# A change to a kernel

A Trainium2 kernel in raw Bass for eight cores. Each change is traced through the code before it is run; then its result is given, and at the end why.

## The inputs

From the reference program:

~~~python
D_MODEL = 1024
BATCH = 1
SEQ = 1024
DEPTH = 1
DEC_BATCH = 8
DEC_SEQ = 1
PAST_LEN = 1024
PAGE_SIZE = 128
HEAD_DIM = 64
W_MIX = D_MODEL
W_SB = W_MIX // 2
W_FOX = W_MIX - W_SB
H_SB = W_SB // HEAD_DIM
H_FOX = W_FOX // HEAD_DIM
N_HEADS = H_SB + H_FOX
D_FF = 4 * D_MODEL
N_META = 16
Q_BLOCK = 128
N_IN = 3 * W_SB + 3 * W_FOX + H_FOX
EPS = 1e-6
NEG = -1e30
FORGET_BIAS_INIT = 2.0
kernel_name = "hymba_stickbreaking_fox_decode_step"
_drawn_inputs = setup_inputs
def setup_inputs(seed: int = 0) -> dict:
    key = jax.random.key(seed)
    ks = jax.random.split(key, 24)
    n_pages = PAST_LEN // PAGE_SIZE
    n_used = DEC_BATCH * n_pages
    n_pool = n_used + (n_used + 3) // 4
    nrm = lambda k, shape, s=1.0: jax.random.normal(k, shape, jnp.float32) * s
    gain = lambda k, shape: 1.0 + nrm(k, shape, 0.05)
    page_table = jax.random.permutation(ks[5], n_pool)[:n_used].reshape(DEC_BATCH, n_pages).astype(jnp.int32)
    return {
        "x_prompt": nrm(ks[0], (BATCH, SEQ, D_MODEL)),
        "x_sample": nrm(ks[1], (DEC_BATCH, DEC_SEQ, D_MODEL)),
        "cache_k": nrm(ks[2], (DEPTH, n_pool, PAGE_SIZE, N_HEADS, HEAD_DIM)),
        "cache_v": nrm(ks[3], (DEPTH, n_pool, PAGE_SIZE, N_HEADS, HEAD_DIM)),
        "cache_logf": jax.nn.log_sigmoid(FORGET_BIAS_INIT + nrm(ks[4], (DEPTH, n_pool, PAGE_SIZE, H_FOX))),
        "page_table": page_table,
        "meta_tokens": nrm(ks[6], (N_META, D_MODEL)),
        "norm_attn": gain(ks[7], (DEPTH, D_MODEL)),
        "w_in": nrm(ks[8], (DEPTH, D_MODEL, N_IN), D_MODEL ** -0.5),
        "b_forget": FORGET_BIAS_INIT + nrm(ks[9], (DEPTH, H_FOX), 0.5),
        "q_norm": gain(ks[10], (DEPTH, HEAD_DIM)),
        "k_norm": gain(ks[11], (DEPTH, HEAD_DIM)),
        "out_norm_sb": gain(ks[12], (DEPTH, W_SB)),
        "out_norm_fox": gain(ks[13], (DEPTH, W_FOX)),
        "w_out": nrm(ks[14], (DEPTH, W_MIX, D_MODEL), W_MIX ** -0.5),
        "norm_mlp": gain(ks[15], (DEPTH, D_MODEL)),
        "w_up": nrm(ks[16], (DEPTH, D_MODEL, D_FF), D_MODEL ** -0.5),
        "w_down": nrm(ks[17], (DEPTH, D_FF, D_MODEL), D_FF ** -0.5),
    }
def setup_inputs(seed=0):
    import zlib
    import numpy as np
    out = dict(_drawn_inputs(seed))
    spreads = {}
    factors = {}
    for name, (base, spread) in spreads.items():
        noise = np.random.default_rng([zlib.crc32(name.encode()), seed]).standard_normal(out[name].shape)
        drawn = base * np.exp(spread * noise) if base else spread * noise
        out[name] = __import__('jax').numpy.asarray(drawn.astype(out[name].dtype))
    for name, factor in factors.items():
        out[name] = (out[name] * factor).astype(out[name].dtype)
    return out
~~~

## The kernel

This version passes the check below. Parts that the changes do not touch are left out, as marked.

~~~python
from contextlib import ExitStack
import numpy as np
import concourse.bass as bass
import concourse.mybir as mybir
from concourse.alu_op_type import AluOpType as ALU
F32 = mybir.dt.float32
F32R = mybir.dt.float32r
BF16 = mybir.dt.bfloat16
I32 = mybir.dt.int32
ACT = mybir.ActivationFunctionType
AX = mybir.AxisListType
CORES = 8
P = 128
D = 1024
KT = D // P
SEQ, META = 1024, 16
TP = META + SEQ
SAMPLE = TP
T = TP + 2
OWN = SEQ // CORES
NQ = OWN + 1
HD = 64
NH, H_FOX = 16, 8
PAIRS = NH // 2
SB_PAIRS = PAIRS // 2
GROUPS = 4
GW = D // GROUPS
NBLK = 9
PAGES, PAGE = 8, 128
FF = 4 * D
FT = FF // P
EPS = 1e-6
SCALE = HD ** -0.5
NEG = -1e30
BIG = float(2.0 ** 60)
CHUNKS = [(0, 348), (348, 696), (696, T)]
THIRD = 348
TZ = 3 * THIRD
RAW = 4
LATE = 16
RING = 4
CACHE = 6
LAST = 13
TILE = 32
TILES = P // TILE
Z_BANK, TURN_BANKS, OUT_BANK, JOB_BANKS = 0, (3, 7), 4, (5, 6)
WARM_BANK = 5
FRONT_BANKS = (0, 1, 2, 3, 4, 7)
FRONT_BLOCKS, ARRIVING = len(FRONT_BANKS), 5
GATED = GW + H_FOX
HALF = 4 * GATED
SUM_COL = GATED + 8
WARM_UP = 8
def first_query(block):
    return max(0, OWN - (P // CORES) * (block + 1))
TURN_FROM = first_query(3)
def key_jobs(p):
    return [("K", p, ci) for ci in range(len(CHUNKS))]
def norm_jobs(p):
    return [("N", p, ci) for ci in range(len(CHUNKS))]
def value_jobs(g, a, b):
    return [("V", g, blk) for blk in range(a, b)]
def out_jobs(*tiles):
    return [("O", i) for i in tiles]
FILL = {
# ... lines 66 to 83 left out
BEFORE_SCORES = {12: norm_jobs(7), 13: out_jobs(2)}
BEFORE_VALUES = {13: [("dec_shift",)] + out_jobs(3), 14: [("dec_pages", 1)], 15: out_jobs(7)}
JOBS = [(n, job) for n in sorted(FILL) for job in FILL[n] + BEFORE_SCORES.get(n, []) + BEFORE_VALUES.get(n, [])]
JOB = {job: i for i, (_, job) in enumerate(JOBS)}
BY_ACT = ("own_sum", "V", "q_sum", "N", "spread", "o_sum")
def emptied(job):
    act = job[0] in BY_ACT
    return sum((o[0] in BY_ACT) == act for _, o in JOBS[:JOB[job] + 1])
FIRST = [("x", 0), ("V", 0, 0), ("x", 1), ("x", 2), ("x", 3), ("V", 0, 1)] + [("x", k) for k in range(4, KT)]
STREAM = ([("q", 0), ("K", 0), ("q", 1), ("K", 1), ("q", 2),
# ... lines 94 to 96 left out
PLACE = {item: i for i, item in enumerate(STREAM)}
N_OUT = KT
LAG = 2
LATE_ORDER = [at for j in range(FT + LAG) for at in (("up", j), ("down", j - LAG)) if 0 <= at[1] < FT]
WEIGHTS = [item for item in STREAM if item[0] in "VKq"]
SPLITS = [("V", 0, 0), ("V", 0, 1)] + [s for s in STREAM if s[0] in "KV"]
SPLIT_AT = {-1: [("V", 0, 0), ("V", 0, 1), ("K", 0), ("K", 1)], 0: [("V", 1, 0), ("V", 1, 1)], 1: [("K", 2)], 3: [("K", 3)],
            4: [("V", 2, 0), ("V", 2, 1)], 5: [("K", 4)], 7: [("K", 5)], 8: [("V", 3, 0), ("V", 3, 1)], 9: [("K", 6)],
            11: [("K", 7)]}
EARLY_SPLITS = (3, 7)
assert [s for n in sorted(SPLIT_AT) for s in SPLIT_AT[n]] == SPLITS
SQUARES = 3
ACT_FRONT = [("hi", 0), ("square", 0), ("V", 0, 0), ("hi", 1), ("square", 1), ("hi", 2), ("square", 2), ("hi", 3), ("V", 0, 1),
             ("square", 3), ("hi", 4), ("square", 4), ("hi", 5), ("square", 5), ("hi", 6), ("hi", 7), ("square", 6), ("square", 7)]
DVE_FRONT = [("lo", 0), ("V", 0, 0), ("lo", 1), ("add", 1), ("lo", 2), ("add", 2), ("lo", 3), ("V", 0, 1), ("lo", 4), ("add", 3),
             ("lo", 5), ("add", 4), ("lo", 6), ("lo", 7), ("add", 5), ("add", 6), ("add", 7)]
def value_width(g):
    return GW if g else GATED
def split_place(b, item):
    at = item[2] * HALF if item[0] == "V" else 2 * HALF
    width = 4 * value_width(item[1]) if item[0] == "V" else D
    return slice(at, at + width)
def value_weights(b, g, k):
    at = k // 4 * HALF + k % 4 * value_width(g)
    return [b[n][:, at:at + value_width(g)] for n in ("w_hi", "w_lo")]
def split_source(b, item):
    if item[:2] == ("V", 0):
        return b["cache"][:, :, :].rearrange("p s n -> p (s n)")[:, item[2] * HALF:(item[2] + 1) * HALF]
    return b["raw"][:, PLACE[item] % RAW, 0:D]
def split_arrived(eng, s, item):
    if item[:2] == ("V", 0):
        eng.wait_ge(s["v0_in"][item[2]], 16)
    else:
        raw_ready(eng, s, PLACE[item])
def x_tile(b, k):
    if k < RAW:
        return b["raw"][:, k, :]
    return b["v"][:, :, :, :].rearrange("p g j n -> p (g j n)")[:, (k - RAW) * T:(k - RAW + 1) * T]
def second(b):
    return b["turned"][:, 1, :, :].rearrange("p j t -> p (j t)")[:, 0:T]
def square_of(b, k):
    if k % SQUARES == 2:
        return b["rstd"][:, :]
    if not k:
        return b["norm"][:, 0:T]
    return second(b) if k % SQUARES else b["w"][:, 0:T]
def split_count(item):
    return SPLITS.index(item) + 1
def split_before(item):
    if item[0] == "V":
        return JOB[("V", item[1] - 1, NBLK - 1)] + 1 if item[1] else 0
    return JOB[("K", item[1] - 1, len(CHUNKS) - 1)] + 1 if item[1] else 0
UNITS = [(which, half, page) for half in range(2) for which in "kv" for page in range(PAGES)]
KEY_PAGES_AT = {1: (0, [0, 1]), 2: (0, [2, 3]), 3: (0, [4]), 4: (0, [5]), 5: (0, [6, 7]), 10: (1, [0, 1]), 11: (1, [2, 3, 4]), 12: (1, [5, 6, 7])}
GATHERED_AT = {4: [("v", 0, 2), ("v", 0, 3)], 5: [("v", 0, 4)], 6: [("v", 0, 5), ("v", 0, 0)], 7: [("v", 0, 1), ("v", 0, 6), ("v", 0, 7)],
# ... lines 152 to 154 left out
def unit_slot(u):
    return u % CACHE if u < PAGES else u % PAGES
def unit_arrived(unit):
    u = UNITS.index(unit)
    return unit_slot(u), 16 * sum(unit_slot(o) == unit_slot(u) for o in range(u + 1))
def cache_slot(b, slot):
    if slot < CACHE:
        return b["cache"][:, slot, :]
    return b["a"][:, (slot - CACHE) * (D // 2):(slot - CACHE + 1) * (D // 2)]
def f(ap):
    return ap.bitcast(F32)
def bias_place(b, n):
    if n in (LAST, LAST + 2):
        return b["v"][:, 0, :, :].rearrange("p j n -> p (j n)")[:, 0:TZ]
    return b["decay"][:, :]
def page_logs(b):
    return b["o"][0:PAGES, :, :].rearrange("p k t -> p (k t)")[:, 0:PAGE * H_FOX]
def flat(ap):
    return ap.rearrange("p a b -> p (a b)")
class Memory:
    def __init__(self, nc, stack):
        self.nc, self.stack = nc, stack
    def buf(self, name, *shape, dtype=F32):
        return self.stack.enter_context(self.nc.sbuf_tensor("sb_" + name, [P, *shape], dtype))
    def sem(self, name):
        return self.stack.enter_context(self.nc.semaphore(name))
    def sems(self, name, n):
        return [self.sem(f"{name}{i}") for i in range(n)]
def decoder(nc, d):
    with ExitStack() as keep:
        m = Memory(nc, keep)
        ps = keep.enter_context(nc.psum_tensor("ps", [P, 8, 512], F32))
# ... lines 187 to 192 left out
                  v_out=m.sems("v_out", 2))
# ... lines 194 to 201 left out
def attention_phase(nc, d, b, s, m):
    b |= dict(
        w_hi=m.buf("w_hi", 2 * HALF + D, dtype=F32R), w_lo=m.buf("w_lo", 2 * HALF + D, dtype=F32R),
# ... lines 205 to 211 left out
        identb=m.buf("identb", P, dtype=BF16), gate_tok=m.buf("gate_tok", NBLK, H_FOX),
        rcol=m.buf("rcol", NBLK), rown=m.buf("rown", NQ), own_sq=m.buf("own_sq", NQ), q_sq=m.buf("q_sq", 2, NQ),
        qk_gain=m.buf("qk_gain", 2), bias=m.buf("bias", 1), lf_new=m.buf("lf_new", 1), own_col=m.buf("own_col", 1),
        page=m.buf("page", PAGES, dtype=I32), page_f=m.buf("page_f", PAGES), part_i=m.buf("part_i", 2, dtype=I32), page_id=m.buf("page_id", 1, dtype=I32),
        part=m.buf("part", 1), rows_f=m.buf("rows_f", 3, PAGES), rows=m.buf("rows", 2, PAGES, dtype=I32),
        lfp=m.buf("lfp", PAGES, H_FOX), mx=m.buf("mx", 2), nmx=m.buf("nmx", 2), den=m.buf("den", 2), rden=m.buf("rden", 2),
        dec_s=m.buf("dec_s", 2, PAGES, H_FOX), dec_sp=m.buf("dec_sp", PAGES, H_FOX), dec_t=m.buf("dec_t", PAGES + 1, H_FOX),
        dec_own=m.buf("dec_own", SB_PAIRS), dec_mx=m.buf("dec_mx", H_FOX), dec_m8=m.buf("dec_m8", 1),
        dec_m=m.buf("dec_m", H_FOX), after=m.buf("after", 2, PAGES, H_FOX), dec_den=m.buf("dec_den", 2, H_FOX), dec_rden=m.buf("dec_rden", H_FOX), new_w=m.buf("new_w", H_FOX), own_head=m.buf("own_head", H_FOX))
    b |= dict(o_sq=b["q"][:, 0:SB_PAIRS, :], on=b["q"][:, 0:SB_PAIRS, :])
    names = ("ones built filled copied x_sq x_hi x_lo summed gate_tok gate_proj h_own own_sq own_sum col_sums sums "
             "rstd rcol rown gate_biased gate_exp gate_cap gate_log gate decay_sum "
             "rows_out bias_in biased w_hi w_lo job act_empty dve_empty z e_done capped l_done softplus scanned x_done p_done "
             "mx nmx p_raw rden turn turn_act turn_dve pv o_moved q_sq q_norm q_done k_sq k_norm k_done ks_hi ks_lo "
             "qs_hi qs_lo own_in front_v front_moved ramp masks o_sq2 o_part o_root on "
             "rows cache_prod after dec_k dec_exp dec_cap dec_log "
             "dec_sp dec_w own_prod dec_mx dec_e dec_part dec_m dec_scaled dec_rden new_w on_fox").split()
    s |= {n: m.sem(n) for n in names}
    constants(nc, d, b, s)
    with nc.Block() as block:
        heads_sync(block, d, b, s)
        heads_pool(block, d, b, s)
        heads_scalar(block, b, s)
        heads_vector(block, b, s)
        heads_tensor(block, b, s)
def load_raw(sp, d, b, s, i):
    slot = i % RAW
    if STREAM[i][0] == "W":
        sp.dma_start(b["raw"][:, slot, 0:D], d["w_late"][STREAM[i][1]]).then_inc(s["raw_in"][slot], 16)
    else:
        sp.dma_start(b["raw"][:, slot, 0:D], d["w_first"][WEIGHTS.index(STREAM[i])]).then_inc(s["raw_in"][slot], 16)
def raw_ready(eng, s, i):
    eng.wait_ge(s["raw_in"][i % RAW], 16 * (i // RAW + 2))
def x_landed(s, k):
    return s["raw_in"][k] if k < RAW else s["x_in"][k - RAW]
def load_first(sp, d, b, s, item):
    if item[0] == "x":
        sp.dma_start(x_tile(b, item[1]), d["x_all"][item[1]]).then_inc(x_landed(s, item[1]), 16)
    else:
        sp.dma_start(split_source(b, item), d["w_v0"][item[2]]).then_inc(s["v0_in"][item[2]], 16)
N_LOADS, N_EARLY = 4, 3
def front_buffers(b):
    return b["a"][:, 0:KT * NQ], b["turned"][:, 0, :, :].rearrange("p j t -> p (j t)")[:, 0:TP], b["k"][:, 0:TP]
def warm_up(pe, b, times):
    for _ in range(times):
        pe.matmul(b["ps"][:, WARM_BANK, 0:P], b["ones"][:, :], b["ones"][:, :], start=True, stop=True)
def constants(nc, d, b, s):
    with nc.Block() as block:
        @block.sync
        def _(sp):
            sp.dma_start(b["gains"][:, :], d["gains"]).then_inc(s["first_loads"], 16)
            for item in FIRST[:N_EARLY]:
                load_first(sp, d, b, s, item)
        @block.gpsimd
        def _(pool):
            shapes = [(b["ident"][:, :], 0.0, 1, -1, ALU.not_equal, 1.0),
                      (b["ntri"][:, :], -1.0, 1, -1, ALU.is_ge, 0.0),
                      (b["later"][:, :], 1.0, 1, -1, ALU.is_gt, 0.0)]
            pool.iota(b["part_i"][:, 0:1], [[1, 1]], base=0, channel_multiplier=1).then_inc(s["built"], 1)
            for ap, start, _, _, _, _ in shapes:
                pool.memset(ap, start).then_inc(s["filled"], 1)
            pool.wait_ge(s["filled"], len(shapes))
            for ap, _, cm, step, op, fill in shapes:
                pool.affine_select(out=ap, in_=ap, compare_op=op, fill=fill, base=0, pattern=[[step, P]],
                                   channel_multiplier=cm).then_inc(s["built"], 1)
        @block.scalar
        def _(act):
            act.preload_act_table_set("natural_log_exp_and_others")
        @block.tensor
        def _(pe):
            pe.wait_ge(s["ones"], 1)
            warm_up(pe, b, WARM_UP)
        @block.vector
        def _(dve):
            dve.memset(b["ones"][:, :], 1.0).then_inc(s["ones"], 1)
            dve.memset(b["negones"][:, :], -1.0)
            dve.memset(b["one"][:, :], 1.0)
            dve.memset(b["eps"][:, :], EPS)
            dve.memset(b["blockones"][:, :], 0.0).then_inc(s["copied"], 1)
            dve.memset(b["decay"][:, TP:], NEG).then_inc(s["copied"], 1)
            dve.memset(b["own_head"][:, :], 0.0).then_inc(s["copied"], 1)
            dve.memset(b["norm"][:, T:], 0.0)
            dve.memset(f(b["ks"][:, :, T:]), 0.0)
            dve.wait_ge(s["copied"], 3)
            dve.memset(b["blockones"][0:HD, 0:HD], 1.0)
            dve.memset(b["blockones"][HD:P, HD:P], 1.0)
            dve.wait_ge(s["built"], 4)
            dve.tensor_copy(b["part"][:, :], b["part_i"][:, 0:1]).then_inc(s["copied"], 1)
            dve.tensor_copy(b["identb"][:, :], b["ident"][:, :])
            for tile in range(TILES):
                rows, at = slice(tile * TILE, (tile + 1) * TILE), tile * (TILE + H_FOX)
                dve.tensor_copy(b["own_head"][rows, :], b["ident"][rows, at:at + H_FOX])
def heads_sync(block, d, b, s):
    @block.sync
    def _(sp):
        for item in FIRST[N_EARLY:]:
            load_first(sp, d, b, s, item)
        sp.dma_start(b["page_id"][0:PAGES, :], d["pages"].rearrange("(p o) -> p o", o=1)).then_inc(s["id_in"], 16)
        sp.dma_start(b["page"][:, :], d["pages"].partition_broadcast(P)).then_inc(s["loads"], 16)
        sp.dma_start(b["own_col"][:, :], d["own_col"]).then_inc(s["loads"], 16)
        sp.dma_start(b["x_own"][:, :, :], d["x_own"]).then_inc(s["own_in"], 16)
        sp.dma_start(b["qk_gain"][:, :], d["qk_gain"]).then_inc(s["loads"], 16)
        sp.dma_start(b["bias"][0:H_FOX, :], d["b_forget"]).then_inc(s["loads"], 16)
        for i in range(len(STREAM)):
            before = STREAM[i - RAW] if i >= RAW else ("x", i)
            if before[0] == "x":
                sp.wait_ge(s["x_lo"], before[1] + 1)
                sp.wait_ge(s["x_sq"], before[1] + 1)
            elif before[0] == "q":
                sp.wait_ge(s["job"], JOB[before] + 1)
            elif before[0] == "W":
                sp.wait_ge(s["job"], JOB[("O", 2 * before[1] + 1)] + 1)
            else:
                sp.wait_ge(s["w_lo"], split_count(before))
            load_raw(sp, d, b, s, i)
            if STREAM[i] == ("W", RAW - 1):
                sp.wait_ge(s["job"], JOB[("K", PAIRS - 1, len(CHUNKS) - 1)] + 1)
            for late in range(*LATE_AT.get(STREAM[i], (0, 0))):
                load_late(sp, d, b, s, late)
LATE_AT = {("W", RAW - 1): (0, 6), ("W", 5): (6, 10), ("W", 6): (10, 12), ("W", 7): (12, LATE)}
def late_tile(b, i):
    return b["late"][:, i % LATE * D:(i % LATE + 1) * D]
def load_late(sp, d, b, s, i):
    sp.dma_start(late_tile(b, i), d["w_late"][N_OUT + i]).then_inc(s["late_in"][i % LATE], 16)
def heads_pool(block, d, b, s):
    @block.gpsimd
    def _(pool):
        def gather(u):
            which, half, page = UNITS[u]
            slot, _ = unit_arrived(UNITS[u])
            earlier = [o for o in range(u) if unit_slot(o) == slot]
            if half and which == "k":
                pool.wait_ge(s["job"], JOB[("dec_out", 0)] + 1)
            elif earlier:
                pool.wait_ge(s["dec_k"], half * PAGES + UNITS[earlier[-1]][2] + 1)
            elif slot >= CACHE:
                pool.wait_ge(s["scanned"], NH // 2)
            pool.indirect_dma_start(
                cache_slot(b, slot), None, d["cache_k" if which == "k" else "cache_v"],
                bass.IndirectOffsetOnAxis(ap=b["rows"][:, half, page:page + 1], axis=0)).then_inc(
                    s["cache_in"][slot], 16)
        def bias(n):
            place = bias_place(b, n)
            if n == NH // 2:
                pool.wait_ge(s["rows_out"], 16)
            elif n == LAST:
                pool.wait_ge(s["pv"], LAST - 1)
                pool.wait_ge(s["v_out"][0], 64)
                pool.memset(place[:, TP:], NEG)
            elif n == LAST + 1:
                pool.wait_ge(s["mx"], LAST - NH // 2)
            else:
                pool.wait_ge(s["mx"], n - NH // 2 - (n == LAST + 2))
            pool.dma_start(place[:, 0:TP], d["decay_rows"][n - NH // 2].partition_broadcast(P)).then_inc(s["bias_in"], 16)
            pool.wait_ge(s["bias_in"], 16 * (n - NH // 2 + 1))
            pool.tensor_tensor(place[:, 0:TP], place[:, 0:TP], b["mask_fox"][:, 0:TP], ALU.add).then_inc(s["biased"], 1)
        def keys_out(p):
            if p < SB_PAIRS:
                pool.wait_ge(s["dve_empty"], emptied(("K", p, 2)))
            else:
                pool.wait_ge(s["k_done"], p - SB_PAIRS + 1)
            pool.dma_start(d["k_out"][p], b["k"][:, 0:SAMPLE + 1]).then_inc(s["k_out"], 16)
        def values_out(g):
            pool.wait_ge(s["act_empty"], emptied(("V", g, NBLK - 1)))
            pool.dma_start(d["v_out"][g, 0:SEQ].rearrange("(j p) n -> p j n", p=P), b["v"][:, g % 2, 0:NBLK - 1, :]
                           ).then_inc(s["v_out"][g % 2], 16)
            pool.dma_start(d["v_out"][g, SEQ:], b["v"][0:META + 1, g % 2, NBLK - 1, :]).then_inc(s["v_out"][g % 2], 16)
        _, ramp, _ = front_buffers(b)
        pool.wait_ge(s["id_in"], 16)
        pool.indirect_dma_start(page_logs(b), None, d["cache_logf"],
                                bass.IndirectOffsetOnAxis(ap=b["page_id"][0:PAGES, :], axis=0)).then_inc(s["lf_in"], 16)
        pool.iota(ramp.bitcast(I32), [[1, TP]], base=0, channel_multiplier=0).then_inc(s["built"], 1)
        pool.wait_ge(s["w_lo"], split_count(("V", 0, 1)))
        pool.wait_ge(s["rows"], 1)
        for u in range(CACHE):
            gather(u)
        pool.wait_ge(s["gate"], 1)
        pool.dma_start(d["nl_out"], second(b)[0:H_FOX, 0:SAMPLE + 1]).then_inc(s["nl_out"], 16)
        pool.wait_ge(s["decay_sum"], 1)
        pool.dma_start(d["decay_rows"], b["decay"][0:H_FOX, 0:TP]).then_inc(s["rows_out"], 16)
        values_out(0)
        keys_out(0)
        for n in range(NH):
            if n == 2:
                bias(NH // 2)
            elif NH // 2 <= n < LAST:
                bias(n + 1)
            if n % 2 == 0 and n < 6:
                keys_out(n // 2 + 1)
            if n == 3:
                gather(CACHE)
                gather(CACHE + 1)
            for which, half, page in GATHERED_AT.get(n, ()):
                gather(UNITS.index((which, half, page)))
            if n % 2 == 1 and 7 <= n < 14:
                keys_out(n // 2 + 1)
            if n in (3, 7, 11):
                values_out(n // 4 + 1)
            if n in (12, 13):
                bias(n + 2)
        pool.wait_ge(s["nl_out"], 16)
        pool.wait_ge(s["k_out"], 16 * PAIRS)
        for i in range(2):
            pool.wait_ge(s["v_out"][i], 32 * GROUPS // 2)
def thirds(x):
    return x[:, 0:TZ].rearrange("p (c n) -> p c n", n=THIRD)
def row_sums(psf):
    return psf[:, 0:T]
def column_sums(ps):
    return ps[:, FRONT_BANKS[0], SUM_COL:SUM_COL + NBLK]
def front_values(ps, blk):
    return ps[:, FRONT_BANKS[blk], 0:GATED]
def heads_scalar(block, b, s):
    ps, psf = b["ps"], b["psf"]
    gain, eps, one = b["gains"], b["eps"], b["one"]
    own_sq, _, _ = front_buffers(b)
    @block.scalar
    def _(act):
        def split_high(item):
            split_arrived(act, s, item)
            if split_before(item):
                act.wait_ge(s["job"], split_before(item))
            act.activation(b["w_hi"][:, split_place(b, item)], split_source(b, item), ACT.Copy).then_inc(s["w_hi"], 1)
        def gate_columns(blk, rows, bank):
            act.activation(b["gate_tok"][0:rows, blk, :], bank[0:rows, GW:GATED], ACT.Copy, scale=b["rcol"][0:rows, blk:blk + 1])
        def empty(job):
# ... lines 438 to 441 left out
            if kind == "own_sum":
                act.activation(b["rown"][:, :], bank[:, 0:NQ], ACT.Ln, scale=1.0 / D, bias=eps[:, :]
                               ).then_inc(s["act_empty"], 1)
                act.wait_ge(s["act_empty"], emptied(job))
                act.activation(b["rown"][:, :], b["rown"][:, :], ACT.Exp, scale=-0.5).then_inc(s["rown"], 1)
            elif kind == "V":
                _, g, blk = job
                rows = P if blk < NBLK - 1 else T - SEQ
                if blk == 0 and g >= 2:
                    act.wait_ge(s["pv"], 4 * (g - 1))
                    act.wait_ge(s["v_out"][g % 2], 32 * (g // 2))
                if not g:
                    gate_columns(blk, rows, bank)
                act.activation(b["v"][0:rows, g % 2, blk, :], bank[0:rows, 0:GW], ACT.Copy,
                               scale=b["rcol"][0:rows, blk:blk + 1]).then_inc(s["act_empty"], 1)
            elif kind == "q_sum":
                act.activation(flat(b["q_sq"][:, :, :]), bank[:, 0:2 * NQ], ACT.Ln, scale=1.0 / HD, bias=eps[:, :]
                               ).then_inc(s["act_empty"], 1)
            elif kind == "N":
                t0, t1 = CHUNKS[job[2]]
                act.activation(b["norm"][:, t0:t1], bank[:, 0:t1 - t0], ACT.Ln, scale=1.0 / HD, bias=eps[:, :]
                               ).then_inc(s["act_empty"], 1)
            elif kind == "o_sum":
                act.activation(b["o_root"][:, :], bank[:, 0:NQ], ACT.Ln, scale=2.0 / D, bias=eps[:, :]
                               ).then_inc(s["act_empty"], 1)
                act.wait_ge(s["act_empty"], emptied(job))
                act.activation(b["o_root"][:, :], b["o_root"][:, :], ACT.Exp, scale=-0.5).then_inc(s["o_root"], 1)
            elif kind == "spread":
                if job[1]:
                    act.wait_ge(s["dec_k"], PAGES)
                act.activation(b["q_spread"][:, :], bank, ACT.Copy).then_inc(s["act_empty"], 1)
        def queries_high(p, h):
            at, other = slice(h * HD, (h + 1) * HD), slice((1 - h) * HD, (2 - h) * HD)
            act.activation(b["qs"][at, h, 0, :], b["q"][at, p, 0:OWN], ACT.Copy).then_inc(s["qs_hi"], 1)
            act.activation(b["qs"][other, h, 0, :], b["q"][at, p, 0:OWN], ACT.Copy).then_inc(s["qs_hi"], 1)
        def own_keys_high(p, h):
            at = slice(h * HD, (h + 1) * HD)
            if h == 0:
                keys_ready(p)
            act.activation(b["ks"][at, h, 0:T], b["k"][at, :], ACT.Copy).then_inc(s["ks_hi"], 1)
        def keys_high(p, h):
            queries_high(p, h)
            own_keys_high(p, h)
        def root_keys(p):
            act.wait_ge(s["act_empty"], emptied(("N", p, len(CHUNKS) - 1)))
            act.activation(b["norm"][:, 0:T], b["norm"][:, 0:T], ACT.Exp, scale=-0.5).then_inc(s["k_norm"], 1)
        def weights_of(n):
            h = n % 2
            act.wait_ge(s["z"], n + 1)
            act.wait_ge(s["nmx"], n - 7)
            act.activation(b["w"][:, 0:TP], b["w"][:, 0:TP], ACT.Exp, bias=b["nmx"][:, h:h + 1],
                           accum_out=b["den"][:, h:h + 1]).then_inc(s["p_raw"], 1)
        def turned_low(n):
            if n == 1:
                act.wait_ge(s["nl_out"], 16)
            if n > 1:
                act.wait_ge(s["pv"], n // 2 * 2)
            act.wait_ge(s["turn"], 3 * n + 1)
            act.activation(b["turned"][:, n % 2, 0:4, TURN_FROM:], ps[:, TURN_BANKS[0], :].rearrange("p (j t) -> p j t", j=4)[:, :, TURN_FROM:],
                           ACT.Copy).then_inc(s["turn_act"], 1)
        def turned_tail(n):
            act.wait_ge(s["turn"], 3 * n + 3)
            act.activation(b["turned"][0:META, n % 2, NBLK - 1, :], ps[0:META, TURN_BANKS[0], 0:P], ACT.Copy
                           ).then_inc(s["turn_act"], 1)
        def out_moved(p):
            act.wait_ge(s["pv"], 2 * p + 2)
            act.activation(b["o"][:, p, 0:OWN], ps[:, OUT_BANK, 0:OWN], ACT.Copy).then_inc(s["o_moved"], 1)
        def queries_ready(p):
            if p >= SB_PAIRS:
                act.wait_ge(s["q_done"], (p - SB_PAIRS) // 2 + 1)
            else:
                act.wait_ge(s["dve_empty"], emptied(("q", p)))
        def keys_ready(p):
            if p >= SB_PAIRS:
                act.wait_ge(s["k_done"], p - SB_PAIRS + 1)
            else:
                act.wait_ge(s["dve_empty"], emptied(("K", p, 2)))
        def front_empty(blk):
            if blk >= ARRIVING:
                gate_columns(blk, P, front_values(ps, blk))
            act.activation(b["v"][:, 0, blk, :], front_values(ps, blk)[:, 0:GW], ACT.Copy, scale=b["rcol"][:, blk:blk + 1]
                           ).then_inc(s["front_moved"], 1)
# ... lines 524 to 539 left out
        act.wait_ge(s["col_sums"], 1)
        act.activation(b["rcol"][:, :], column_sums(ps), ACT.Ln, scale=1.0 / D, bias=eps[:, :]).then_inc(s["rcol"], 1)
        act.wait_ge(s["rcol"], 1)
        act.activation(b["rcol"][:, :], b["rcol"][:, :], ACT.Exp, scale=-0.5).then_inc(s["rcol"], 1)
# ... lines 544 to 555 left out
        act.wait_ge(s["sums"], 1)
        act.activation(b["rstd"][:, :], row_sums(psf), ACT.Ln, scale=1.0 / D, bias=eps[:, :]).then_inc(s["rstd"], 1)
        act.wait_ge(s["rstd"], 1)
        act.activation(b["rstd"][:, :], b["rstd"][:, :], ACT.Exp, scale=-0.5).then_inc(s["rstd"], 1)
# ... lines 560 to 563 left out
        act.activation(b["a"][0:H_FOX, 0:T], ps[0:H_FOX, 0:3, :].rearrange("p b n -> p (b n)")[:, 0:T], ACT.Identity,
                       bias=b["bias"][0:H_FOX, :]).then_inc(s["gate_biased"], 1)
        act.wait_ge(s["gate_biased"], 1)
        act.activation(b["w"][0:H_FOX, 0:T], b["a"][0:H_FOX, 0:T], ACT.Exp, scale=-1.0).then_inc(s["gate_exp"], 1)
        act.wait_ge(s["gate_cap"], 1)
        act.activation(b["w"][0:H_FOX, 0:T], b["w"][0:H_FOX, 0:T], ACT.Ln, bias=one[0:H_FOX, :]).then_inc(s["gate_log"], 1)
        queries_ready(0)
        keys_high(0, 0)
        split_high(SPLIT_AT[-1][3])
        keys_high(0, 1)
        for n in range(LAST):
# ... lines 575 to 577 left out
            if not fox:
                act.wait_ge(s["z"], n + 1)
                if n == 0:
                    act.wait_ge(s["gate"], 1)
                act.activation(thirds(b["a"]), ps[:, 0:3, 0:THIRD], ACT.Exp).then_inc(s["e_done"], 1)
                act.wait_ge(s["capped"], n + 1)
                act.activation(b["a"][:, 0:TZ], b["a"][:, 0:TZ], ACT.Ln, bias=one[:, :]).then_inc(s["l_done"], 1)
                for job in mine[:min(first, 1)]:
                    empty(job)
                for item in SPLIT_AT.get(n, ()) if n in EARLY_SPLITS else ():
                    split_high(item)
                for job in mine[1:first]:
                    empty(job)
                act.wait_ge(s["x_done"], n + 1)
                act.activation(b["w"][:, 0:TP], b["w"][:, 0:TP], ACT.Exp).then_inc(s["p_done"], 1)
            else:
                weights_of(n)
            if n == 8:
                act.wait_ge(s["dve_empty"], emptied(("dec_stick",)))
                act.activation(b["dec_s"][:, 0], b["dec_s"][:, 0], ACT.Exp).then_inc(s["dec_w"], 1)
            if n == 6:
                act.wait_ge(s["dec_k"], PAGES)
                act.activation(b["dec_sp"][:, :, :], b["dec_s"][:, 0], ACT.Exp).then_inc(s["dec_exp"], 1)
                act.wait_ge(s["dec_cap"], 1)
                act.activation(b["dec_sp"][:, :, :], b["dec_sp"][:, :, :], ACT.Ln, bias=one[:, :]).then_inc(s["dec_log"], 1)
            later, splits = mine[first:], () if n in EARLY_SPLITS else SPLIT_AT.get(n, ())
            new_keys = n % 2 == 1 and p + 1 < PAIRS
            if new_keys and p + 1 >= SB_PAIRS:
                last_norm = ("N", p + 1, len(CHUNKS) - 1)
                before = later.index(last_norm) + 1 if last_norm in later else 0
# ... lines 608 to 624 left out
            if n in (2, 4):
                g = n // 2 - 1
                act.wait_ge(s["dve_empty"], emptied(("q", 5 + 2 * g)))
                if g:
                    act.wait_ge(s["q_done"], 1)
                act.activation(b["q_sq"][:, :, :], b["q"][:, SB_PAIRS + 2 * g:SB_PAIRS + 2 * g + 2, :], ACT.Square
                               ).then_inc(s["q_sq"], 1)
            if n % 2 == 0 and SB_PAIRS <= p + 1 < PAIRS:
                act.wait_ge(s["dve_empty"], emptied(("K", p + 1, 2)))
                if p + 1 > SB_PAIRS:
                    act.wait_ge(s["k_done"], p + 1 - SB_PAIRS)
# ... lines 636 to 642 left out
            if n in (3, 5):
                act.wait_ge(s["act_empty"], emptied(("q_sum", n // 2 - 1)))
                act.activation(flat(b["q_sq"][:, :, :]), flat(b["q_sq"][:, :, :]), ACT.Exp, scale=-0.5
                               ).then_inc(s["q_norm"], 1)
            if n % 2:
                out_moved(p)
            if n == 9:
                act.wait_ge(s["dve_empty"], emptied(("dec_out", 0)))
                act.wait_ge(s["o_moved"], SB_PAIRS)
                act.activation(b["o_sq"][:, :, :], b["o"][:, 0:SB_PAIRS, :], ACT.Square).then_inc(s["o_sq2"], 1)
        queries_ready(7)
        queries_high(7, 0)
        weights_of(13)
        own_keys_high(7, 0)
        keys_high(7, 1)
        turned_low(13)
        turned_tail(13)
        weights_of(14)
        act.wait_ge(s["dve_empty"], emptied(("dec_shift",)))
        act.activation(b["dec_t"][:, :, :], b["dec_t"][:, :, :], ACT.Exp).then_inc(s["dec_e"], 1)
        out_moved(6)
        turned_low(14)
        turned_tail(14)
        weights_of(15)
        turned_low(15)
        turned_tail(15)
        out_moved(7)
def page_sums(b, half):
    return b["q_spread"][:, :] if half else cache_slot(b, 0)
def heads_vector(block, b, s):
    ps, psf = b["ps"], b["psf"]
    gain = b["gains"]
    own_sq, ramp_i, ramp = front_buffers(b)
    @block.vector
    def _(dve):
        def split_low(item):
            dve.wait_ge(s["w_hi"], split_count(item))
            dve.tensor_tensor(b["w_lo"][:, split_place(b, item)], split_source(b, item), f(b["w_hi"][:, split_place(b, item)]),
                              ALU.subtract).then_inc(s["w_lo"], 1)
        def empty(job):
            i = JOB[job]
# ... lines 684 to 745 left out
        def keys_low(p, h):
            at, other = slice(h * HD, (h + 1) * HD), slice((1 - h) * HD, (2 - h) * HD)
            dve.wait_ge(s["qs_hi"], 4 * p + 2 * h + 2)
            for out in (at, other):
                dve.tensor_tensor(b["qs"][out, h, 1, :], b["q"][at, p, 0:OWN], f(b["qs"][at, h, 0, :]), ALU.subtract
                                  ).then_inc(s["qs_lo"], 1)
            dve.wait_ge(s["ks_hi"], 2 * p + h + 1)
            dve.tensor_tensor(b["ks"][other, h, 0:T], b["k"][at, :], f(b["ks"][at, h, 0:T]), ALU.subtract).then_inc(s["ks_lo"], 1)
        def later_pages(x, which):
            sums = b["after"][:, which]
            dve.memset(sums[:, PAGES - 1, :], 0.0).then_inc(s["after"], 1)
            for page in range(PAGES - 2, -1, -1):
                dve.wait_ge(s["after"], which * PAGES + PAGES - 1 - page)
                dve.tensor_tensor(sums[:, page, :], sums[:, page + 1, :], x[:, page + 1, :], ALU.add).then_inc(s["after"], 1)
# ... lines 760 to 791 left out
        dve.memset(b["mask_fox"][:, TP:], NEG)
        dve.tensor_scalar(b["mask_sb"][:, 0:TP], ramp, b["own_col"][:, :], NEG, ALU.is_le, ALU.mult).then_inc(s["masks"], 1)
        dve.tensor_scalar(b["mask_fox"][:, 0:TP], ramp, b["own_col"][:, :], NEG, ALU.is_lt, ALU.mult).then_inc(s["masks"], 1)
        dve.wait_ge(s["own_sq"], 1)
        dve.tensor_reduce(b["own_sq"][:, :], own_sq.rearrange("p (k t) -> p t k", t=NQ), AX.X, ALU.add).then_inc(s["own_sum"], 1)
# ... lines 797 to 827 left out
        def last_keys():
            k, i = b["k"][:, :], SB_PAIRS - 1
            dve.wait_ge(s["k_norm"], i + 1)
            dve.scalar_tensor_tensor(k, k, b["qk_gain"][:, 1:2], b["norm"][:, 0:T], ALU.mult, ALU.mult
                                     ).then_inc(s["k_done"], 1)
            dve.wait_ge(s["k_done"], i + 1)
            dve.tensor_tensor(b["dec_own"][:, i:i + 1], k[:, SAMPLE:SAMPLE + 1], b["q"][:, PAIRS - 1, OWN:NQ], ALU.mult
                              ).then_inc(s["own_prod"], 1)
        def largest(n):
            h = n % 2
            dve.wait_ge(s["z"], n + 1)
            dve.wait_ge(s["turn"], 3 * n)
            dve.wait_ge(s["biased"], n - 7)
            dve.tensor_tensor_reduce(thirds(b["w"]), ps[:, 0:3, 0:THIRD], thirds(bias_place(b, n)), 1.0, NEG, ALU.add, ALU.max,
                                     b["mx"][:, h:h + 1]).then_inc(s["mx"], 1)
            dve.wait_ge(s["mx"], n - 7)
            dve.tensor_scalar(b["nmx"][:, h:h + 1], b["mx"][:, h:h + 1], -1.0, None, ALU.mult).then_inc(s["nmx"], 1)
        def normalise(n):
            h, w = n % 2, b["w"][:, 0:TP]
            dve.wait_ge(s["p_raw"], n - 7)
            dve.reciprocal(b["rden"][:, h:h + 1], b["den"][:, h:h + 1]).then_inc(s["rden"], 1)
            dve.wait_ge(s["rden"], n - 7)
            dve.tensor_scalar(w, w, b["rden"][:, h:h + 1], None, ALU.mult).then_inc(s["p_done"], 1)
        def turned_high(n):
            if n == 1:
                dve.wait_ge(s["nl_out"], 16)
            if n > 1:
                dve.wait_ge(s["pv"], n // 2 * 2)
            dve.wait_ge(s["turn"], 3 * n + 2)
            dve.tensor_copy(b["turned"][:, n % 2, 4:8, :], ps[:, TURN_BANKS[1], :].rearrange("p (j t) -> p j t", j=4)
                            ).then_inc(s["turn_dve"], 1)
        for n in range(LAST):
# ... lines 860 to 863 left out
            if not fox:
                dve.wait_ge(s["e_done"], n + 1)
                dve.tensor_scalar(sp_, sp_, BIG, None, ALU.min).then_inc(s["capped"], 1)
                if mine and mine[0][0] == "q":
                    empty(mine[0])
                    first = 1
                dve.wait_ge(s["l_done"], n + 1)
                dve.tensor_tensor(thirds(sp_), thirds(sp_), z, ALU.max).then_inc(s["softplus"], 1)
                if n:
                    dve.wait_ge(s["turn"], 3 * n)
                dve.wait_ge(s["softplus"], n + 1)
                dve.tensor_tensor_scan(w, sp_, sp_, 0.0, ALU.add, ALU.max).then_inc(s["scanned"], 1)
                if mine and mine[first][0] in ("q", "K"):
                    empty(mine[first])
                    first += 1
                dve.wait_ge(s["scanned"], n + 1)
                dve.tensor_tensor(thirds(w), z, thirds(w), ALU.subtract).then_inc(s["x_done"], 1)
# ... lines 881 to 938 left out
                    dve.scalar_tensor_tensor(b["on"][:, k, :], b["o"][:, k, :], gain[:, 2 * KT + k:2 * KT + k + 1],
                                             b["o_root"][:, :], ALU.mult, ALU.mult).then_inc(s["on"], 1)
# ... lines 941 to 983 left out
def three_passes(pe, out, hi, lo, start, stop):
    pe.matmul(out, hi[0], hi[1], start=start, stop=False, skip_group_check=True)
    pe.matmul(out, hi[0], lo[1], start=False, stop=False, skip_group_check=True)
    return pe.matmul(out, lo[0], hi[1], start=False, stop=stop, skip_group_check=True)
# ... lines 988 to 1167 left out
        def column_sums_of_squares():
            pe.wait_ge(s["summed"], KT - 1)
            for blk in range(NBLK):
                last = pe.matmul(column_sums(ps)[:, blk:blk + 1], b["norm"][:, blk * P:(blk + 1) * P], b["ones"][:, 0:1],
                                 start=False, stop=True, skip_group_check=True)
            last.then_inc(s["col_sums"], 1)
        def row_sums_of_squares():
            pe.wait_ge(s["front_moved"], 3)
            pe.wait_ge(s["gate_tok"], 1)
            for t0, t1 in [(0, 512), (512, 1024), (1024, T)]:
                last = pe.matmul(row_sums(psf)[:, t0:t1], b["ones"][:, :], b["norm"][:, t0:t1], start=True, stop=True,
                                 skip_group_check=True)
            last.then_inc(s["sums"], 1)
        def gate_turn():
            pe.wait_ge(s["rstd"], 1)
            pe.wait_ge(s["front_moved"], FRONT_BLOCKS)
            pe.wait_ge(s["act_empty"], emptied(("V", 0, NBLK - 1)))
            for blk in range(NBLK):
                rows = min(P, T - blk * P)
                last = pe.transpose(psf[0:H_FOX, blk * P:blk * P + rows], b["gate_tok"][0:rows, blk, :], b["ident"][0:rows, 0:rows])
            last.then_inc(s["gate_proj"], 1)
        warm_up(pe, b, WARM_UP + 6)
        def front_pass(k, tokens, weights, start, stop):
            for blk in range(FRONT_BLOCKS):
                last = pe.matmul(front_values(ps, blk), tokens[:, k, blk * P:(blk + 1) * P], weights, start=start, stop=stop,
                                 skip_group_check=True)
                if stop and blk in (ARRIVING - 1, FRONT_BLOCKS - 1):
                    last.then_inc(s["front_v"], 1)
# ... lines 1196 to 1212 left out
        for job in FILL[-1][5:]:
# ... lines 1214 to 1239 left out
PROJ_FIRST, PROJ_SECOND = (0, 1, 2), (3, 4)
def proj_place(ps, t):
    return ps[:, t // 3, t % 3 * NQ:(t % 3 + 1) * NQ]
def fox_out(pe, b, s, t, pairs):
    item = ("W", KT // 2 + t // 2)
    raw_ready(pe, s, PLACE[item])
    w = b["raw"][:, PLACE[item] % RAW, 0:D].rearrange("p (t k n) -> p t k n", t=2, k=SB_PAIRS)
    for k in pairs:
        last = pe.matmul(proj_place(b["ps"], t), w[:, t % 2, k, :], b["o"][:, k, :], start=(t % 3 == 0 and k == 0),
                         stop=(k == SB_PAIRS - 1), skip_group_check=True)
    return last
def mlp_phase(nc, d, b, s, m):
# ... lines 1252 to 1265 left out
    DOWN_BANKS, TOKEN_BANKS, NEW_BANKS, UP_BANKS = (4, 5), (6, 7), (0, 1), (3, 0, 1, 2)
    PROJ_GROUPS = [(0, 3), (3, 6), (6, 8)]
    def rooted(g):
        return 2 * g + 1
    def added(g):
        return 2 * g + 2
    def scaled(k):
        return k + 1
    def up_bank(j):
        return ps[:, UP_BANKS[j % 4], 0:NQ]
    def relu(j):
        return 3 * j + 1
    def squared(j):
        return 3 * j + 2
    def u_high(j):
        return 3 * j + 3
    def u_low(j):
        return 3 * j + 3 if j + 1 < FT else 3 * j + 2
    def weighed(j):
        return u_low(j) + 1
    def tile(kind, j):
        return late_tile(b, LATE_ORDER.index((kind, j)))
    def ready(eng, kind, j):
        i = LATE_ORDER.index((kind, j))
        eng.wait_ge(s["late_in"][i % LATE], 16 * (i // LATE + 1))
# ... lines 1291 to 1308 left out
            def down_high(j):
                ready(act, "down", j)
                if j >= RING:
                    act.wait_ge(down, j - RING + 1)
                act.activation(d_hi[:, j % RING, :], tile("down", j), ACT.Copy).then_inc(d_high, 1)
# ... lines 1314 to 1352 left out
            def down_low(j):
                dve.wait_ge(d_high, j + 1)
                dve.tensor_tensor(d_lo[:, j % RING, :], tile("down", j), f(d_hi[:, j % RING, :]), ALU.subtract).then_inc(low, 1)
# ... lines 1356 to 1402 left out
            def up_tile(j):
                ready(pe, "up", j)
                if j < 4:
                    pe.wait_ge(x_made, rooted(len(PROJ_GROUPS) - 1))
                else:
                    pe.wait_ge(u_made, relu(j - 4))
                for k in range(KT):
                    if j == 0:
                        pe.wait_ge(x_read, scaled(k))
                    last = pe.matmul(up_bank(j), tile("up", j)[:, k * P:(k + 1) * P], h2[:, k, :], start=(k == 0),
                                     stop=(k == KT - 1))
                last.then_inc(up, 1)
            def down_tile(j):
                pe.wait_ge(low, u_low(j))
                for uu, ww in ((u_hi, d_hi), (u_hi, d_lo), (u_lo, d_hi)):
                    for i, part_of in enumerate(halves):
                        last = pe.matmul(ps[:, DOWN_BANKS[i], :], uu[:, j % RING, :], ww[:, j % RING, part_of],
                                         start=(j == 0 and uu is u_hi and ww is d_hi), stop=(j == FT - 1 and uu is u_lo),
                                         skip_group_check=True)
                last.then_inc(down, 1)
            def token_sums():
                pe.wait_ge(x_part, 1)
                pe.wait_ge(o_root, 1)
                pe.matmul(ps[:, 7, 0:1], sum1[:, 0:OWN], b["ones"][:, 0:1], start=True, stop=True, skip_group_check=True)
                pe.matmul(ps[:, 7, 1:2], sum1[:, OWN:NQ].broadcast_to([P, P]), b["ones"][:, 0:1], start=False, stop=True,
                          skip_group_check=True).then_inc(x_sum, 1)
            def turn_rows(first):
                pe.wait_ge(x_root, 1)
                if not first:
                    pe.wait_ge(turn_moved, 2)
                for k in range(KT):
                    bank, at = TOKEN_BANKS[k // 4], slice(k % 4 * P, (k % 4 + 1) * P)
                    columns = x1[:, k, 0:OWN] if first else x1[:, k, OWN:NQ]
                    last = pe.transpose(ps[0:(P if first else 1), bank, at], columns, b["ident"][:, :])
                last.then_inc(turned, 1)
# ... lines 1438 to 1450 left out
def build(nc, n_pool):
    inputs = dict(
        x_all=[KT, P, T], x_own=[P, KT, NQ], w_first=[len(WEIGHTS), P, D], w_late=[N_OUT + len(LATE_ORDER), P, D],
        w_v0=[2, P, HALF], gains=[P, 3 * KT], qk_gain=[P, 2], b_forget=[H_FOX, 1], own_col=[P, 1],
        cache_k=[n_pool * PAGE * 2, D // 2], cache_v=[n_pool * PAGE * 2, D // 2], cache_logf=[n_pool, PAGE * H_FOX])
    outputs = dict(y_out=[NQ, D], k_out=[PAIRS, P, SAMPLE + 1], v_out=[GROUPS, SAMPLE + 1, GW], nl_out=[H_FOX, SAMPLE + 1])
    d = {n: nc.dram_tensor(n, shape, F32, kind="ExternalInput").ap() for n, shape in inputs.items()}
    d["pages"] = nc.dram_tensor("pages", [PAGES], I32, kind="ExternalInput").ap()
    d |= {n: nc.dram_tensor(n, shape, F32, kind="ExternalOutput").ap() for n, shape in outputs.items()}
    d["decay_rows"] = nc.dram_tensor("decay_rows", [H_FOX, TP], F32, kind="Internal").ap()
    decoder(nc, d)
def kernel(x_prompt, x_sample, cache_k, cache_v, cache_logf, page_table, meta_tokens, norm_attn, w_in, b_forget, q_norm,
# ... lines 1463 to 1469 left out
    def tiles(w):
        r, c = w.shape
        return w.reshape(r // P, P, c // P, P).transpose(2, 1, 0, 3).reshape(c // P, P, r)
# ... lines 1473 to 1484 left out
    qk_gain = arr(np.stack([np.tile(np.asarray(g)[0], 2) for g in (q_norm, k_norm)], axis=1))
# ... lines 1486 to 1519 left out
~~~

## The check

Each version is built for the chip and then run in the instruction-level simulator with its race detector on. The run must end, and the outputs must be finite and agree with the reference within bounds. A version can fail by a data race, a semaphore race, a deadlock, NaN or inf, wrong values, a read of memory that it has not written, or a refusal by the build. The simulator fills memory that was never written with NaN and refuses most reads of bytes that still belong to an earlier tile.

## Change 1, to the kernel above

~~~diff
--- before.py
+++ after.py
@@ -221,17 +221,18 @@
     b |= dict(o_sq=b["q"][:, 0:SB_PAIRS, :], on=b["q"][:, 0:SB_PAIRS, :])
     names = ("ones built filled copied x_sq x_hi x_lo summed gate_tok gate_proj h_own own_sq own_sum col_sums sums "
              "rstd rcol rown gate_biased gate_exp gate_cap gate_log gate decay_sum "
-             "rows_out bias_in biased w_hi w_lo job act_empty dve_empty z e_done capped l_done softplus scanned x_done p_done "
+             "rows_out first_bias biased w_hi w_lo job act_empty dve_empty z e_done capped l_done softplus scanned x_done p_done "
              "mx nmx p_raw rden turn turn_act turn_dve pv o_moved q_sq q_norm q_done k_sq k_norm k_done ks_hi ks_lo "
              "qs_hi qs_lo own_in front_v front_moved ramp masks o_sq2 o_part o_root on "
              "rows cache_prod after dec_k dec_exp dec_cap dec_log "
              "dec_sp dec_w own_prod dec_mx dec_e dec_part dec_m dec_scaled dec_rden new_w on_fox").split()
     s |= {n: m.sem(n) for n in names}
+    s["bias_in"] = m.sems("bias_in", 2)
     constants(nc, d, b, s)
     with nc.Block() as block:
         heads_sync(block, d, b, s)
         heads_pool(block, d, b, s)
-        heads_scalar(block, b, s)
+        heads_scalar(block, d, b, s)
         heads_vector(block, b, s)
         heads_tensor(block, b, s)
 def load_raw(sp, d, b, s, i):
@@ -350,20 +351,16 @@
                 cache_slot(b, slot), None, d["cache_k" if which == "k" else "cache_v"],
                 bass.IndirectOffsetOnAxis(ap=b["rows"][:, half, page:page + 1], axis=0)).then_inc(
                     s["cache_in"][slot], 16)
-        def bias(n):
+        def add_mask(n):
             place = bias_place(b, n)
-            if n == NH // 2:
-                pool.wait_ge(s["rows_out"], 16)
-            elif n == LAST:
+            if n == LAST:
                 pool.wait_ge(s["pv"], LAST - 1)
                 pool.wait_ge(s["v_out"][0], 64)
                 pool.memset(place[:, TP:], NEG)
-            elif n == LAST + 1:
-                pool.wait_ge(s["mx"], LAST - NH // 2)
+            if n > NH // 2:
+                pool.wait_ge(s["bias_in"][n % 2], 16 * ((n - NH // 2 + 1) // 2))
             else:
-                pool.wait_ge(s["mx"], n - NH // 2 - (n == LAST + 2))
-            pool.dma_start(place[:, 0:TP], d["decay_rows"][n - NH // 2].partition_broadcast(P)).then_inc(s["bias_in"], 16)
-            pool.wait_ge(s["bias_in"], 16 * (n - NH // 2 + 1))
+                pool.wait_ge(s["first_bias"], 16)
             pool.tensor_tensor(place[:, 0:TP], place[:, 0:TP], b["mask_fox"][:, 0:TP], ALU.add).then_inc(s["biased"], 1)
         def keys_out(p):
             if p < SB_PAIRS:
@@ -393,9 +390,11 @@
         keys_out(0)
         for n in range(NH):
             if n == 2:
-                bias(NH // 2)
-            elif NH // 2 <= n < LAST:
-                bias(n + 1)
+                pool.wait_ge(s["rows_out"], 16)
+                pool.dma_start(bias_place(b, NH // 2)[:, 0:TP], d["decay_rows"][0].partition_broadcast(P)).then_inc(s["first_bias"], 16)
+                add_mask(NH // 2)
+            elif n in (8, 9):
+                add_mask(n + 1)
             if n % 2 == 0 and n < 6:
                 keys_out(n // 2 + 1)
             if n == 3:
@@ -407,8 +406,10 @@
                 keys_out(n // 2 + 1)
             if n in (3, 7, 11):
                 values_out(n // 4 + 1)
+            if 10 <= n < LAST:
+                add_mask(n + 1)
             if n in (12, 13):
-                bias(n + 2)
+                add_mask(n + 2)
         pool.wait_ge(s["nl_out"], 16)
         pool.wait_ge(s["k_out"], 16 * PAIRS)
         for i in range(2):
@@ -421,7 +422,7 @@
     return ps[:, FRONT_BANKS[0], SUM_COL:SUM_COL + NBLK]
 def front_values(ps, blk):
     return ps[:, FRONT_BANKS[blk], 0:GATED]
-def heads_scalar(block, b, s):
+def heads_scalar(block, d, b, s):
     ps, psf = b["ps"], b["psf"]
     gain, eps, one = b["gains"], b["eps"], b["one"]
     own_sq, _, _ = front_buffers(b)
@@ -491,6 +492,11 @@
             act.wait_ge(s["nmx"], n - 7)
             act.activation(b["w"][:, 0:TP], b["w"][:, 0:TP], ACT.Exp, bias=b["nmx"][:, h:h + 1],
                            accum_out=b["den"][:, h:h + 1]).then_inc(s["p_raw"], 1)
+        def fetch_bias(n):
+            if n == LAST:
+                act.wait_ge(s["pv"], LAST - 1)
+                act.wait_ge(s["v_out"][0], 64)
+            act.dma_start(bias_place(b, n)[:, 0:TP], d["decay_rows"][n - NH // 2].partition_broadcast(P)).then_inc(s["bias_in"][n % 2], 16)
         def turned_low(n):
             if n == 1:
                 act.wait_ge(s["nl_out"], 16)
@@ -592,6 +598,9 @@
                 act.activation(b["w"][:, 0:TP], b["w"][:, 0:TP], ACT.Exp).then_inc(s["p_done"], 1)
             else:
                 weights_of(n)
+                fetch_bias(n + 1)
+                if n == LAST - 1:
+                    fetch_bias(n + 2)
             if n == 8:
                 act.wait_ge(s["dve_empty"], emptied(("dec_stick",)))
                 act.activation(b["dec_s"][:, 0], b["dec_s"][:, 0], ACT.Exp).then_inc(s["dec_w"], 1)
@@ -653,6 +662,7 @@
         queries_ready(7)
         queries_high(7, 0)
         weights_of(13)
+        fetch_bias(15)
         own_keys_high(7, 0)
         keys_high(7, 1)
         turned_low(13)
~~~

### Trace

1. Hunks in order.
 - Names: `bias_in` becomes `first_bias`; `s["bias_in"] = m.sems("bias_in", 2)` is new; `heads_scalar` gains `d`.
 - Pool: `bias(n)` becomes `add_mask(n)`. The DMA and the `mx` waits go; `n == LAST` keeps its waits and memset. The wait is `bias_in[n % 2]`, or `first_bias` for head 8.
 - Pool loop: at n=2 the first row is loaded and masked; `add_mask` 9 and 10 come early in trips 8 and 9; 11, 12 and 13 move behind gathers, `keys_out` and `values_out` in trips 10 to 12; 14 and 15 follow as before.
 - ACT: `fetch_bias(n)` issues the DMA. It follows `weights_of(n)` for n=8..12; the trip at n=12 fetches 13 and 14, and 15 follows `weights_of(13)`.
 - Buffers: `decay`, `v[:, 0]`, DRAM `decay_rows`.

2. Semaphore values. The target is `16 * ((n - 8 + 1) // 2)`.
 - Odd heads, `bias_in[1]`: 9→16, 11→32, 13→48, 15→64.
 - Even heads, `bias_in[0]`: 10→16, 12→32, 14→48.
 - Each fetch adds 16 to its parity's semaphore, so the totals of 64 and 48 match the last waits. Head 8 uses `first_bias` once, 16.
 - `biased` rises 1 (8), 2 (9), 3 (10), 4 (11), 5 (12), 6 (13), 7 (14), 8 (15). `largest(n)` waits `n - 7`, so head 13 waits for 6. The order of the masks is unchanged.

3. Can two DMAs in flight share one of these semaphores? The Trainium skill's DMA page warns that a wait can be met by partial increments of a second DMA on one semaphore.
 - Fetch 11 follows `weights_of(10)`, which waits `nmx` ≥ 3. That comes from `largest(10)`, which waits `biased` ≥ 3, after Pool has met its waits for 9 and 10.
 - Fetch 13 follows `nmx` ≥ 5, hence `biased` ≥ 5, hence the wait for 11. Fetch 14 is on the other parity, and the wait for 12 is already met.
 - Fetch 15 follows `nmx` ≥ 6, hence `biased` ≥ 6, hence `bias_in[1]` ≥ 48 was met.
 - Fetches 13 and 14 are in flight together, but on separate semaphores. No wait has two possible sources.

4. Is `decay` overwritten while DVE still reads it? At n=8 ACT executes `act.wait_ge(s["nmx"], n - 7)` and then issues fetch 9. `nmx` is raised after `dve.wait_ge(s["mx"], n - 7)`, and `mx` is the increment of the very instruction that reads `bias_place`. So the read by head 8 has ended, and Pool's add of the mask ended before it through `biased`. The middle trip is alike: fetch 11 follows `nmx` ≥ 3. Fetch 14 at n=12 follows `nmx` ≥ 5, after head 12, the last reader of `decay` before 14. The removed `mx` waits are thus replaced by `nmx` waits on the issuing engine.

5. `decay_rows` in DRAM: is it written before ACT reads it? Pool waits `rows_out` ≥ 16 at n=2, then loads head 8 and raises `biased`. DVE waits `biased`, raises `mx` and `nmx`, and ACT waits `nmx`. The write is ordered before every fetch.

6. Head 13 in `v[:, 0]`. Readers are the values products of heads 8 to 11 and the output DMA of group 2. `fetch_bias(13)` waits `pv` ≥ 12 and `v_out[0]` ≥ 64; groups 0 and 2 contribute 32 each, so 64 means all four DMAs landed. Pool also waits for both before `pool.memset(place[:, TP:], NEG)`. The memset touches columns 1040..1043, the DMA 0..1039, so they can overlap in time without shared bytes. The add that raises `biased` follows the memset on Pool. Each Q7 core keeps its own partitions in order, and the add completes only with all eight, so `largest(13)` sees the tail. Fetch 15 reuses the place after `nmx` ≥ 6, so head 13's read is over; the NEG tail stays.

7. Does the wait in fetch 13 stall ACT for ever? In trip 11 ACT runs `out_moved(5)`, which waits `pv` ≥ 12, so that wait is already met at n=12. Pool issues `values_out(2)` in trip 7, and `weights_of(12)` needed `add_mask(12)` from Pool's trip 11, so the output DMAs are issued. Both waits end.

8. Pool now depends on ACT's `weights_of` where it depended on DVE's `mx`. Is there a cycle?
 - `add_mask(9)` at Pool trip 8 needs ACT through `weights_of(8)`. The value pages of half 0 shown are gathered by trip 7. `dec_k` ≥ 8 needs only keys gathered by trip 3.
 - `add_mask(10)` at trip 9 needs ACT's trip 8; its printed decode wait is `dec_stick`, fed by half 0 keys.
 - `add_mask(11)` onward stands behind gathers. Second-half values wait for `dec_k`, from DVE pages of trips 10, 11 and 12. Part of `GATHERED_AT` is left out; its printed entries for pages 0 to 5 use pages from one or two trips earlier. A gather in Pool trip n that needs DVE trip n or earlier does not need `add_mask(n + 1)`.

9. Reordered output waits. At Pool trip 11 `keys_out(6)` now precedes `add_mask(12)`: it waits `k_done` ≥ 3. Those keys feed pair 6, whose scores must exist before `largest(12)` can run, so they do not need head 12's bias. `values_out(3)` waits for block 8 of group 3. Would ACT empty it only after `weights_of(12)`? That would be a cycle. `FILL` is left out, so its place is not shown. The weights for group 3 are split at n=8, the first block needs `pv` ≥ 8 and `v_out[1]` ≥ 32, and head 12 reads group 3. The printed `values_out` trips 3, 7, 11 are each the trip before a group's first head, which fits emptying by trip 11. Nothing printed makes a cycle; a small doubt stays.
 - At trip 13 `keys_out(7)` still precedes `add_mask(15)`, as before, and `last_keys` waits on `k_norm`, with no printed dependence on head 15.

10. Is the DMA legal on ACT? The Trainium skill says a cast needs GpSimd and that a float32r destination always casts. The dtype lines of `v` and `decay` are left out. `x_tile` places x loads in `b["v"]` without bitcast, and `sp.dma_start(x_tile(...), d["x_all"])` runs from F32 on SP, which is under the same rule; so `v` is no float32r. `decay` is memset without `f(...)`, where `ks` needs it, and its tiles go through `thirds` unwrapped. The outermost dim is 128, so sixteen engines serve each fetch, with few descriptors each.

11. Names and space: two semaphores more in all, no new buffer. `d` is passed at the only call. `bias_place` is module level. Printed code has no other use of the old `bias_in`; hidden lines of DVE use it nowhere visible.

12. Weighing. The riskiest new access is fetch 13 into `v[:, 0]`, closed by `act.wait_ge(s["v_out"][0], 64)` with `pv` ≥ 12; the reuse by 15 is closed by `nmx` ≥ 6. The remaining risk is a cycle through `values_out(3)` standing before `add_mask(12)`, which the printed lines do not show. The forecast is that the version passes.

Verdict before the run: it passes the check (chance of passing: 88 in 100).

### Result

The version passed the check. It also gave the right result on a Trainium2 chip.

## Why change 1 passed

A near version failed with a semaphore race:

~~~text
SemaphoreRace: Pool (I-381) waits for semaphore $168 bias_in >= 80, which can be met by Activation (I-840) (incremented it to 80) and also by Activation (I-841) (incremented it to 96): on hardware the wait may pass after either.
~~~

From that version to this one:

~~~diff
--- before.py
+++ after.py
@@ -222,5 +222,5 @@
     names = ("ones built filled copied x_sq x_hi x_lo summed gate_tok gate_proj h_own own_sq own_sum col_sums sums "
              "rstd rcol rown gate_biased gate_exp gate_cap gate_log gate decay_sum "
-             "rows_out first_bias bias_in biased w_hi w_lo job act_empty dve_empty z e_done capped l_done softplus scanned x_done p_done "
+             "rows_out first_bias biased w_hi w_lo job act_empty dve_empty z e_done capped l_done softplus scanned x_done p_done "
              "mx nmx p_raw rden turn turn_act turn_dve pv o_moved q_sq q_norm q_done k_sq k_norm k_done ks_hi ks_lo "
              "qs_hi qs_lo own_in front_v front_moved ramp masks o_sq2 o_part o_root on "
@@ -228,4 +228,5 @@
              "dec_sp dec_w own_prod dec_mx dec_e dec_part dec_m dec_scaled dec_rden new_w on_fox").split()
     s |= {n: m.sem(n) for n in names}
+    s["bias_in"] = m.sems("bias_in", 2)
     constants(nc, d, b, s)
     with nc.Block() as block:
@@ -358,5 +359,5 @@
                 pool.memset(place[:, TP:], NEG)
             if n > NH // 2:
-                pool.wait_ge(s["bias_in"], 16 * (n - NH // 2))
+                pool.wait_ge(s["bias_in"][n % 2], 16 * ((n - NH // 2 + 1) // 2))
             else:
                 pool.wait_ge(s["first_bias"], 16)
@@ -496,5 +497,5 @@
                 act.wait_ge(s["pv"], LAST - 1)
                 act.wait_ge(s["v_out"][0], 64)
-            act.dma_start(bias_place(b, n)[:, 0:TP], d["decay_rows"][n - NH // 2].partition_broadcast(P)).then_inc(s["bias_in"], 16)
+            act.dma_start(bias_place(b, n)[:, 0:TP], d["decay_rows"][n - NH // 2].partition_broadcast(P)).then_inc(s["bias_in"][n % 2], 16)
         def turned_low(n):
             if n == 1:
~~~

The riskiest place is the ACT trip at n=12, where `fetch_bias(n + 1)` and, because `n == LAST - 1`, `fetch_bias(n + 2)` are issued back to back. The rows for heads 13 and 14 are then both in flight. The line that keeps this right is `pool.wait_ge(s["bias_in"][n % 2], 16 * ((n - NH // 2 + 1) // 2))`: row 13 counts on the odd semaphore (third odd fetch, 48), row 14 on the even one (third even fetch, 48).

The near version waited `16 * (n - NH // 2)` on one `bias_in`; for n=13 that is 80, the value in the message. Its Activation I-840 and I-841 raise the count to 80 and 96: at 16 for each fetch from head 9 on, these are the fifth and sixth fetches, those for heads 13 and 14. The Trainium skill's DMA page gives the rule: engines finish independently, so a later DMA's partial increments can fill an earlier DMA's count.

Within one parity, fetch 15 follows `weights_of(13)`, whose `nmx` wait leads back through `largest(13)` and `biased` to Pool's met wait for row 13. Destination reuse is guarded by the same `nmx` chain, and the first use of `v[:, 0]` by `pv` and `v_out[0]`.

The trace in hindsight. The forecast was right. Step 3 decided it: "Fetches 13 and 14 are in flight together, but on separate semaphores"; the near version's message shows that hazard on one semaphore. The totals in step 2 recount to 64 and 48.

Step 11's count, "two semaphores more in all", holds: one name, `bias_in`, is exchanged for `first_bias`, and `m.sems("bias_in", 2)` adds two.

Steps 8 and 9 rested partly on left-out lines: entries of `GATHERED_AT`, and `FILL` for where group 3 is emptied. Step 10 inferred the dtypes of `v` and `decay`. The result settles the doubt over `values_out(3)` standing before `add_mask(12)`: there is no cycle there.

To carry over. When DMA loads move to another queue and two can be in flight together, check for each wait that every increment of its semaphore that it does not count is ordered after the wait or after the increments that it counts, and that a wait on the issuing engine replaces each removed buffer-reuse wait.
